# A change to a kernel

A Trainium2 kernel in Tile. Each change is traced through the code before it is run; then its result is given, and at the end why.

## The inputs

From the reference program:

~~~python
D_MODEL = 1024
BATCH = 1
SEQ = 512
DEPTH = 1
A_HEADS = 8
A_KV_HEADS = 2
A_HEAD_DIM = 64
IDX_HEADS = 8
IDX_DIM = 64
TOPK_MAX = 256
B_HEADS = 8
B_HEAD_DIM = 64
A_WIDTH = A_HEADS * A_HEAD_DIM
B_WIDTH = B_HEADS * B_HEAD_DIM
MIX_WIDTH = A_WIDTH + B_WIDTH
A_KV_WIDTH = A_KV_HEADS * A_HEAD_DIM
IDX_Q_WIDTH = IDX_HEADS * IDX_DIM
IN_SPLITS = (A_WIDTH, A_KV_WIDTH, A_KV_WIDTH, IDX_Q_WIDTH, IDX_DIM, IDX_HEADS,
             B_WIDTH, B_WIDTH, B_WIDTH, B_HEADS)
IN_COLS = sum(IN_SPLITS)
Q_BLOCK = 128
N_GROUPS = 4
EXPERTS_PER_GROUP = 8
N_EXPERTS = N_GROUPS * EXPERTS_PER_GROUP
TOPK_EXPERT = 2
D_FF_EXPERT = D_MODEL // 4
N_MOD = 6
EPS = 1e-6
GRID_W = 64
CTX_LEN = 256
N_ADA = 6
DIFF_HEADS = 8
DIFF_DH = 64
Q_W = 2 * DIFF_HEADS * DIFF_DH
K_W = 2 * DIFF_HEADS * DIFF_DH
V_W = DIFF_HEADS * 2 * DIFF_DH
ATTN_OUT = V_W
Q_BLK = 128
ROPE_BASE = 10000.0
SGU_CHUNK = 128
SGU_GROUPS = 8
SGU_W = 1024
SGU_GROUP_W = SGU_W // SGU_GROUPS
Z_W = 2 * SGU_W
PEER_HEADS = 8
def setup_inputs(seed=0):
    out = dict(first_inputs(seed))
    for name, value in second_inputs(seed + 1).items():
        if name != "x":
            out[name + "_2"] = value
    return out
def setup_inputs(seed=0):
    import zlib
    import numpy as np
    out = dict(_drawn_inputs(seed))
    spreads = {}
    factors = {'g_out_a': 6.637,
     'g_out_b': 6.79,
     'g_ffn': 6.056,
     'b_group': 8.0,
     'b_router': 6.998,
     'g_final': 3.298,
     'g_pre_mix_2': 6.171,
     'g_post_mix_2': 8.0,
     'g_pre_ffn_2': 2.774,
     'g_post_ffn_2': 64.0,
     'b_gate_2': 8.0,
     'lambda_q1_2': 4.559,
     'lambda_k1_2': 3.015,
     'lambda_q2_2': 8.0,
     'lambda_k2_2': 8.0,
     'subln_g_2': 50.168,
     'sgu_ln_g_2': 21.702,
     'sgu_ln_b_2': 21.769,
     'sgu_b_2': 21.757}
    for name, (base, spread) in spreads.items():
        noise = np.random.default_rng([zlib.crc32(name.encode()), seed]).standard_normal(out[name].shape)
        drawn = base * np.exp(spread * noise) if base else spread * noise
        out[name] = __import__('jax').numpy.asarray(drawn.astype(out[name].dtype))
    for name, factor in factors.items():
        out[name] = (out[name] * factor).astype(out[name].dtype)
    return out
~~~

## The kernel

This version passes the check below. Parts that the changes do not touch are left out, as marked.

~~~python
from contextlib import ExitStack
import numpy as np
import concourse.bass as bass
import concourse.bacc as bacc
import concourse.tile as tile
from concourse import mybir
from concourse.bass_utils import run_bass_kernel_spmd
F32 = mybir.dt.float32
F32R = mybir.dt.float32r
BF16 = mybir.dt.bfloat16
I32 = mybir.dt.int32
U32 = mybir.dt.uint32
# ... lines 13 to 15 left out
PSUM = bass.MemoryType.PSUM
# ... lines 17 to 20 left out
KC = 8
NEG = -1e30
SENT = -3e38
_COLS = [("c", 8), ("b_ada", 48), ("g_mix", 8), ("g_out", 8), ("g_ffn", 8), ("g_final", 8),
# ... lines 25 to 35 left out
def prep(x):
# ... lines 37 to 39 left out
    vec = {k: v[k].reshape(-1) for k in ("c", "b_ada", "g_mix", "g_ffn", "g_final", "c_2", "c_ctx_2", "b_ada_2",
# ... lines 41 to 45 left out
    a["w_ada"] = wtiles(v["w_ada"][0])
# ... lines 47 to 83 left out
    a["w_ada_2"] = wtiles(v["w_ada_2"][0])
# ... lines 85 to 117 left out
def emit(tc, nc, I, O, dbg=None):
    es = ExitStack()
# ... lines 120 to 122 left out
class Build:
    def __init__(self, tc, nc, I, O, es, dbg):
        self.tc, self.nc, self.I, self.O, self.es, self.dbg = tc, nc, I, O, es, dbg or {}
        self.lo_pool = 0
        self.cuts = 2
    def pool(self, name, bufs=1, **kw):
        return self.es.enter_context(self.tc.tile_pool(name=name, bufs=bufs, **kw))
# ... lines 130 to 132 left out
    def col(self, name, i=0, n=1):
        o = COL[name][0]
        return self.cols[:, o + i:o + i + n]
# ... lines 136 to 150 left out
    def rload(self, src, width=256, kc=KC):
        pool, k = self.turn_of(self.raw, self.nraw)
        self.nraw += 1
        raw = pool.tile([128, kc, width], F32, name="raw", tag="raw", bufs=k)
        self.nc.sync.dma_start(raw, src)
        return raw
    def parts(self, raw, width=256, kc=KC):
# ... lines 158 to 163 left out
        for i in range(self.cuts):
            sl = slice(i * n, i * n + n)
            nc.scalar.copy(hi[:, sl], raw[:, sl])
            (nc.vector, nc.vector if i == 0 else nc.gpsimd, nc.gpsimd)[self.lo_pool].tensor_tensor(
                lo[:, sl], raw[:, sl], hi[:, sl], op=ALU.subtract)
# ... lines 169 to 171 left out
    def mm3(self, ps, lh, ll, rh, rl, kc=KC, first=True, last=True):
        mm = self.nc.tensor.matmul
        for k in range(kc):
            mm(ps, lh(k), rh(k), start=first and k == 0, stop=False)
            mm(ps, lh(k), rl(k), start=False, stop=False)
            mm(ps, ll(k), rh(k), start=False, stop=last and k == kc - 1)
    def rstd_bc(self, src, n, pool, psum, eps=1e-6, width=D):
        nc = self.nc
        acc = pool.tile([128, n], F32, name="rs_acc", tag="s2k", bufs=self.nsk)
        for k in range(KC):
            if k == 0:
                nc.scalar.activation(acc, src[:, 0], AF.Square)
            else:
                sq = pool.tile([128, n], F32, name="rs_sq", tag="s2k", bufs=self.nsk)
# ... lines 186 to 188 left out
        ps = psum.tile([128, 512], F32, name="mm")
        for b in range(nb):
            nc.tensor.matmul(ps[:, b:b + 1], acc[:, b * 128:(b + 1) * 128], self.ones[:, 0:1], start=True, stop=True)
        r = pool.tile([128, nb], F32, name="rs_r", bufs=2)
        nc.scalar.activation(r, ps[:, :nb], AF.Sqrt, bias=self.eps6[:, 0:1], scale=1.0 / width)
        nc.vector.reciprocal(r, r)
        pb = psum.tile([128, 512], F32, name="mm")
# ... lines 196 to 210 left out
    def rows_out(self, i, cols, wk, **kw):
        nc = self.nc
        p = self.ps.tile([128, 512], F32, name="mm")
        n = 128 * len(cols)
        for j, c in enumerate(cols):
            nc.tensor.transpose(p[:KC, 128 * j:128 * j + 128], c, self.ident)
        s = wk.tile([KC, n], F32, name=f"rows{i}", **kw)
        nc.vector.tensor_copy(s, p[:KC, :n])
        for j in range(len(cols)):
            nc.sync.dma_start(self.rowd[i + j].rearrange("(k n) -> k n", k=KC), s[:, 128 * j:128 * j + 128])
    def row_of(self, dst, i):
        self.nc.sync.dma_start(dst, self.rowd[i:i + 1].to_broadcast([128, D]))
    def rows2(self, wk):
        A = wk.tile([128, 2, KC], F32, name="A46")
        for i, (c, g) in enumerate(((16, "g_post_mix_2"), (40, "g_post_ffn_2"))):
            self.nc.vector.tensor_tensor(A[:, i], self.mod2[:, c:c + 8, 0], self.col(g, 0, 8), op=ALU.mult)
        self.rows_out(2, [A[:, 0], A[:, 1]], wk)
    def flip(self, x, pool, bufs=2):
# ... lines 229 to 233 left out
    def run(self):
        nc, I, tc = self.nc, self.I, self.tc
# ... lines 236 to 257 left out
        self.mod = self.cp.tile([128, 48], F32, name="mod")
# ... lines 259 to 265 left out
        if first > 0:
            nc.sync.dma_start(self.mod, I["mod"])
            nc.sync.dma_start(self.mod2, I["mod2"])
        self.pes = ExitStack()
        if first <= 2:
            xes = ExitStack()
            xp = xes.enter_context(tc.tile_pool(name="xp", bufs=1, side="right"))
# ... lines 273 to 275 left out
            wes, hes = ExitStack(), ExitStack()
            self.nraw = self.nhl = 0
            self.raw = [(wes.enter_context(tc.tile_pool(name="raw", bufs=1, reuse_waits="tile")), 3)]
            self.hilo = [(hes.enter_context(tc.tile_pool(name="hilo", bufs=1, reuse_waits="tile")), 2)]
# ... lines 280 to 282 left out
            mes = ExitStack()
            self.wk2a = mes.enter_context(tc.tile_pool(name="wk2a", bufs=1, side="right", reuse_waits="tile"))
# ... lines 285 to 289 left out
            else:
                mes.close()
                xes.close()
        else:
# ... lines 294 to 296 left out
            with ExitStack() as st:
                wk = st.enter_context(tc.tile_pool(name="tmp0", bufs=1, reuse_waits="tile"))
                pw = st.enter_context(tc.tile_pool(name="tmp0p", bufs=1, space=PSUM))
# ... lines 300 to 304 left out
        self.pes.close()
        if last >= 3:
            self.peer()
    def open_psum(self):
        self.ps = self.pes.enter_context(self.tc.tile_pool(name="ps", bufs=3, space=PSUM, reuse_waits="tile"))
    def ada_parts(self, pq, w, cs, r, first, last):
        nc = self.nc
        raw = self.rload(w)
        for k in range(2):
            for q in range(4):
                nc.tensor.matmul(pq[32 * q:32 * q + 32], cs[:, 4 * k + q, 31 - r:63 - r], raw[:, 4 * k + q],
                                 start=first and k == 0, stop=last and k == 1, tile_position=(0, 32 * q))
    def ada_join(self, pq, wk, bname, mod, runs, tile=None):
        nc, V = self.nc, mod.shape[-1]
        s = wk.tile([128, 256], F32, name="ada_s", tag="s2k", bufs=self.nsk)
        nc.scalar.copy(s, pq)
        for j in range(2):
            ps = tile() if tile else self.ps.tile([128, 512], F32, name="mm")
            nc.tensor.matmul(ps[:, :32], s[:, j * 128:(j + 1) * 128], self.sel[:, :32], start=True, stop=True)
            r = 0
            for t0, n in runs:
                o = COL[bname][0] + 2 * t0
                for v in range(V):
                    nc.vector.tensor_tensor(mod[:, 2 * t0:2 * (t0 + n), v].rearrange("p (t j) -> p t j", j=2)[:, :, j],
                                            ps[:, 16 * v + r:16 * v + r + n],
                                            self.cols[:, o:o + 2 * n].rearrange("p (t j) -> p t j", j=2)[:, :, j], op=ALU.add)
                r += n
    def modulate(self, src, rs, A, B, n, pool, hh, hl, keep=None):
        nc = self.nc
        for k in range(KC):
            t = pool.tile([128, n], F32, name="md_t", tag="s2k", bufs=self.nsk)
# ... lines 336 to 338 left out
            else:
                f = pool.tile([128, n], F32, name="md_f", tag="s2k", bufs=self.nsk)
# ... lines 341 to 343 left out
    def slots(self):
# ... lines 345 to 347 left out
        zt = self.raw[0][0].tile([128, D], F32, name="zeros", tag="raw", bufs=3)
        self.nraw += 1
        nc.gpsimd.memset(zt, 0.0)
        nc.sync.dma_start(self.ydr[self.XB:].rearrange("(a p) d -> p a d", p=128), zt.unsqueeze(1).to_broadcast([128, 9, D]))
    def attention1(self):
        nc, tc, I, hh, hl = self.nc, self.tc, self.I, self.hh, self.hl
        self.nsk = 12
        ctx = ExitStack()
        with ctx:
            ps = self.ps = ctx.enter_context(tc.tile_pool(name="ps1", bufs=2, space=PSUM, reuse_waits="tile"))
            pw = ctx.enter_context(tc.tile_pool(name="ps1b", bufs=1, space=PSUM, reuse_waits="tile"))
            wk = ctx.enter_context(tc.tile_pool(name="wk1", bufs=1, reuse_waits="tile"))
# ... lines 360 to 367 left out
            pq = pw.tile([128, 512], F32, name="pq", bufs=1)[:, :256]
            cs = wk.tile([128, KC, 63], F32, name="silu_c")
            nc.gpsimd.memset(cs, 0.0)
            nc.scalar.activation(cs[:, :, 31], self.col("c", 0, 8), AF.Silu)
            mod = self.mod.unsqueeze(2)
# ... lines 373 to 381 left out
            pw0 = [ps.tile([128, 512], F32, name="mm") for _ in range(2)]
            for h in range(4):
                for r in range(2):
                    self.ada_parts(pq, I["w_ada"][4 * r + h], cs, r, r == 0, r == 1)
                if h == 0:
                    raw = self.rload(I["w_idx"][0], 80)
                    wi = []
                    for k in (0, 4):
                        wi.append([wk.tile([128, 4, 80], F32R, name=n, tag="q", bufs=12) for n in ("wih", "wil")])
                        self.split(*wi[-1], raw[:, k:k + 4])
                    w0 = self.wload(I["w_in"][0])
                self.ada_join(pq, wk, "b_ada", mod, [(h, 1), (4 + h, 1)], lambda: pw.tile([128, 512], F32, name="tr", bufs=2))
                k2 = slice(2 * h, 2 * h + 2)
                nc.vector.scalar_tensor_tensor(A[:, k2], self.mod[:, 8 + 2 * h:10 + 2 * h], 1.0,
                                               self.col("g_mix", 2 * h, 2), op0=ALU.add, op1=ALU.mult)
                for k in range(2 * h, 2 * h + 2):
                    a, c = A[:, k:k + 1], self.mod[:, k:k + 1]
                    f = wk.tile([128, T], F32, name="md_f", tag="s2k", bufs=self.nsk)
# ... lines 400 to 408 left out
            nc.scalar.activation(self.sc2, self.col("c_2", 0, 8), AF.Silu)
            cs2 = wk.tile([128, KC, 63], F32, name="silu_c2")
            nc.gpsimd.memset(cs2, 0.0)
            nc.scalar.activation(cs2[:, :, 31], self.col("c_2", 0, 8), AF.Silu)
            nc.scalar.activation(cs2[:, :, 47], self.col("c_ctx_2", 0, 8), AF.Silu)
            H = lambda k: hh[:, k]
            L = lambda k: hl[:, k]
            def fm(w, m, M=128):
                p = ps.tile([128, 512], F32, name="mm")
# ... lines 418 to 434 left out
            iwbf = wk.tile([128, T], F32, name="iwbf", tag="s2k", bufs=self.nsk)
# ... lines 436 to 451 left out
            for b in range(1, NB):
                n = 128 * (b + 1)
                sc = wk.tile([128, 512], F32, name="score", tag="s2k", bufs=self.nsk)
                score[b] = sc
                for h in range(8):
                    g = ps.tile([128, 512], F32, name="mm")
# ... lines 458 to 462 left out
                    rl = wk.tile([128, 512], F32, name="relu", tag="s2k", bufs=self.nsk)
# ... lines 464 to 473 left out
            for t in range(2):
                wh, wl = self.wload(I["w_in"][2 + t])
                for b in range(NB):
                    p = ps.tile([128, 512], F32, name="mm")
# ... lines 478 to 485 left out
            p = fm(w, 128)
            avt = wk.tile([128, T], F32, name="avt", tag="s2k", bufs=self.nsk)
            nc.scalar.copy(avt, p)
            pt = pw.tile([128, 512], F32, name="tr", bufs=2)
            for b in range(NB):
                nc.tensor.transpose(pt[:, b * 128:(b + 1) * 128], avt[:, b * 128:(b + 1) * 128], self.ident)
            nc.vector.tensor_copy(av, pt.rearrange("p (b c) -> p b c", b=NB))
            fb = wk.tile([1, 8], F32, name="fb")
            nc.sync.dma_start(fb, I["b_forget"])
            pf = pw.tile([128, 512], F32, name="tr", bufs=2)
            nc.tensor.matmul(pf[:, :8], self.ones[0:1, :], fb, start=True, stop=True)
            fbb = wk.tile([128, 8], F32, name="fbb")
            nc.vector.tensor_copy(fbb, pf[:, :8])
            f = wk.tile([128, NB, 8], F32, name="f")
            nc.vector.tensor_tensor(f, iwt[:, :, 8:16], fbb.unsqueeze(1).to_broadcast([128, NB, 8]), op=ALU.add)
            e = wk.tile([128, NB, 8], F32, name="fe")
            nc.scalar.activation(e, f, AF.Abs)
            nc.scalar.activation(e, e, AF.Exp, scale=-1.0)
            nc.scalar.activation(e, e, AF.Ln, bias=1.0)
            nc.vector.tensor_scalar_min(f, f, 0.0)
            nc.vector.tensor_sub(f, f, e)
            self.dump("lf", f)
            pf = pw.tile([128, 512], F32, name="tr", bufs=2)
            for b in range(NB):
                for b2 in range(b + 1):
                    nc.tensor.matmul(pf[:, b * 8:(b + 1) * 8], self.tri if b2 == b else self.ones, f[:, b2],
                                     start=b2 == 0, stop=b2 == b)
            cum = wk.tile([128, NB, 8], F32, name="cum")
            nc.vector.tensor_copy(cum, pf[:, :32].rearrange("p (b c) -> p b c", b=NB))
            cr = [wk.tile([128, NB, 2, 4, 32], BF16, name="cr", tag="s2k", bufs=self.nsk) for _ in range(2)]
            for g in range(2):
                nc.gpsimd.memset(cr[g], 0.0)
                nc.vector.memset(cr[g][:, :, :, :, :6], 1.0)
            for i in range(3):
                for g in range(2):
                    q, k, c = cr[g][:, :, 0, :, 3 + i], cr[g][:, :, 1, :, i], cum[:, :, 4 * g:4 * g + 4]
                    nc.vector.tensor_copy(q, c)
                    nc.vector.tensor_scalar_mul(k, q, -1.0)
                    if i < 2:
                        nc.vector.tensor_sub(c, c, q)
            crt = []
            for g in range(2):
                pc = pw.tile([128, 1024], BF16, name="trb", tag="tr", bufs=2)
                for s in range(2):
                    for b in range(NB):
                        nc.tensor.transpose(pc[:, (s * NB + b) * 128:(s * NB + b + 1) * 128],
                                            cr[g][:, b, s].rearrange("p h c -> p (h c)"), self.identb)
# ... lines 533 to 544 stand in the diff
                                self.ada_join(pq, wk, "b_ada", mod, [(t0, t - t0 + 1)])
                            else:
                                self.ada_join(pq, wk, "b_ada_2", self.mod2, [(t0, t - t0 + 1)])
            def forget(j):
                w = self.wload(I["w_in"][7 + j])
                p = fm(w, 0)
                q = [both(p, i) for i in range(2)]
                yield
                p = fm(w, 128)
                ks = [self.stacked(p, i, qtile("ks")) for i in range(2)]
                yield
                def extra(b, i, lg, n):
                    r0 = 32 * (2 * (j % 2) + i)
                    c6 = crt[j // 2][r0:r0 + 6]
                    nc.tensor.matmul(lg[:, :n], c6[:, b * 128:(b + 1) * 128], c6[:, 512:512 + n], start=False, stop=False)
                    nc.tensor.matmul(lg[:, n - 128:n], self.identb, self.causb, start=False, stop=True)
                V = lambda i, s: bv[:, s, 128 * j + 64 * i:128 * j + 64 * i + 64]
                yield q, ks, extra, V, 4 + j
            def sparse(j):
                if j % 2 == 0:
                    self.wq = self.wload(I["w_in"][5 + j // 2])
                p = fm(self.wq, 128 * (j % 2))
                q = [both(p, i) for i in range(2)]
                yield
                yield
                g = j // 2
                def extra(b, i, lg, n):
                    nc.tensor.matmul(lg[:, :n], al[:, 2 * j + i], al[:, 11 - b:12].rearrange("p b c -> p (b c)"),
                                     start=False, stop=False)
                    nc.tensor.matmul(lg[:, :n], self.identb, self.amask[b][:, :n] if b else self.causb, start=False, stop=True)
                yield q, [ak[g]] * 2, extra, lambda i, s: av[:, s, 64 * g:64 * g + 64], j
            def logits(u, b):
                q, ks, extra, _, _ = u
                n = 128 * (b + 1)
                N = max(n, 256)
                bs = slice(b * 128, (b + 1) * 128)
                rs = wk.tile([128, 2], F32, name="at_rs", bufs=4)
                P = []
                for i in range(2):
                    lg = pw.tile([128, 512], F32, name="lg", bufs=2)
                    nc.tensor.matmul(lg[:, :N], q[i][0][:, bs], ks[i][:, :N], start=True, stop=False)
                    nc.tensor.matmul(lg[:, :N], q[i][1][:, bs], ks[i][:, :N], start=False, stop=False)
                    extra(b, i, lg, n)
                    nm = wk.tile([128, 1], F32, name="at_nm", bufs=4)
                    nc.vector.tensor_reduce(nm, lg[:, :n], axis=AX.X, op=ALU.max, negate=True)
                    x = wk.tile([128, 512], F32, name="at_P", tag="s2k", bufs=self.nsk)
                    nc.scalar.activation(x[:, :n], lg[:, :n], AF.Exp, bias=nm, accum_out=rs[:, i:i + 1])
# ... lines 592 to 596 left out
            def turn(b, P):
                n = 128 * (b + 1)
                PT = []
                for i in range(2):
                    pt = pw.tile([128, 512], F32, name="tr", bufs=2)
                    for s in range(b + 1):
                        nc.tensor.transpose(pt[:, s * 128:(s + 1) * 128], P[i][:, s * 128:(s + 1) * 128], self.ident)
                    x = wk.tile([128, NB, 128], F32, name="at_PT", tag="s2k", bufs=self.nsk)
                    (nc.scalar.copy if i else nc.vector.tensor_copy)(x[:, :b + 1].rearrange("p b c -> p (b c)"), pt[:, :n])
                    PT.append(x)
                return PT
            def values(n, u, b, PT):
                _, _, _, V, c = u
                pv = bank[:, 128 * (n % 2):128 * (n % 2) + 128]
                for s in range(b + 1):
                    for i in range(2):
                        nc.tensor.matmul(pv[64 * i:64 * i + 64], V(i, s), PT[i][:, s], start=s == 0, stop=s == b)
                bs = slice(b * 128, (b + 1) * 128)
                nc.scalar.activation(oT[:, c, bs], pv, AF.Copy, scale=self.col("g_out", c))
                if c % 4 == 0:
                    nc.scalar.activation(sq[:, c // 4, bs], pv, AF.Square)
                else:
                    x = wk.tile([128, 128], F32, name="o_s1", bufs=1)
                    nc.scalar.activation(x, pv, AF.Square)
                    nc.gpsimd.tensor_tensor(sq[:, c // 4, bs], sq[:, c // 4, bs], x, op=ALU.add)
                if c == 3:
                    self.split(hh[:, c, bs], hl[:, c, bs], oT[:, c, bs])
                    p = ps.tile([128, 512], F32, name="mm")
                    for i in range(2):
                        nc.tensor.matmul(p[:, i:i + 1], sq[:, i, bs], self.ones[:, 0:1], start=True, stop=True)
                    nc.vector.tensor_copy(self.ro[:, b], p[:, :2])
            gens = [forget(j) for j in range(4)] + [sparse(j) for j in range(4)]
            for _ in range(2):
                next(gens[0])
            self.ro = self.cp.tile([128, NB, 2], F32, name="ro")
            old, new, n = None, None, 0
            for j, gen in enumerate(gens):
                u = next(gen)
                for b in range(NB):
                    if j == 0 and b:
                        m = 128 * (b + 1)
                        sc = score[b]
                        for r in range(16):
                            m8 = wk.tile([128, 8], F32, name="m8", bufs=2)
                            nc.vector.max(m8, sc[:, :m])
                            nc.vector.match_replace(sc[:, :m], m8, sc[:, :m], SENT)
                        nc.vector.tensor_scalar(self.amask[b][:, :m], sc[:, :m], -2e38, NEG, op0=ALU.is_gt, op1=ALU.mult)
                    P = logits(u, b)
                    if j + 1 < len(gens) and b < 2:
# ... lines 646 to 652 stand in the diff
                        for c in (4, 5, 6, 7) if b == 0 else (0, 1):
                            self.split(hh[:, c], hl[:, c], oT[:, c])
                    if new:
                        PT = turn(new[2], new[3])
                    if old:
                        values(*old)
                    if j == 7 and b == 2:
                        self.split(hh[:, 2], hl[:, 2], oT[:, 2])
                    old = (new[0], new[1], new[2], PT) if new else None
                    new = (n, u, b, P)
                    n += 1
            PT = turn(new[2], new[3])
            values(*old)
            values(new[0], new[1], new[2], PT)
            self.lo_pool = 0
            nc.gpsimd.tensor_scalar(self.ro, self.ro, 1.0 / 512, 1e-6, op0=ALU.mult, op1=ALU.add)
            nc.gpsimd.tensor_tensor(self.ro, self.ro, self.phalf, op=ALU.pow)
            self.dump("mod", self.mod)
    def out1(self, wes, hes, first, last):
        nc, I, ps, hh, hl = self.nc, self.I, self.ps, self.hh, self.hl
        wk = self.wk2a
        pes = ExitStack()
        pw = pes.enter_context(self.tc.tile_pool(name="ps1c", bufs=1, space=PSUM, reuse_waits="tile"))
        gm = wk.tile([128, 2 * D], F32, name="gate_m", tag="row", bufs=1)
        part = lambda i: gm[:, D + 288 * i:D + 288 * i + 288].rearrange("p (k n) -> p k n", k=KC)
        wr, wa = part(0), part(1)
        nc.sync.dma_start(wr, I["w_rt"])
        br = wk.tile([1, 36], F32, name="br")
        nc.sync.dma_start(br, I["b_rt"])
        self.mc = wk.tile([128, 318], F32, name="mc")
        nc.sync.dma_start(self.mc, I["moe_cst"])
        self.mx = wk.tile([32, 161], F32, name="mx")
        nc.sync.dma_start(self.mx, I["moe_exp"])
        self.logits = wk.tile([128, NB, 36], F32, name="lg")
        self.r2, rr = {}, {}
        A = wk.tile([128, KC], F32, name="A2")
        nc.vector.scalar_tensor_tensor(A, self.mod[:, 32:40], 1.0, self.col("g_ffn", 0, 8), op0=ALU.add, op1=ALU.mult)
        self.A2, B = A, self.mod[:, 24:32]
        nc.vector.tensor_tensor(wa, wr, A.unsqueeze(2).to_broadcast([128, KC, 36]), op=ALU.mult)
        nc.vector.tensor_tensor(wr, wr, B.unsqueeze(2).to_broadcast([128, KC, 36]), op=ALU.mult)
        pr = ps.tile([128, 512], F32, name="mm")
        nc.tensor.matmul(pr[:, :36], self.ones[0:1, :], br, start=True, stop=False)
        for k in range(KC):
            nc.tensor.matmul(pr[:, :36], self.ones, wr[:, k], start=False, stop=k == KC - 1)
        wc = wr[:, 0]
        nc.vector.tensor_copy(wc, pr[:, :36])
        s2 = wk.tile([128, NB, 2], F32, name="x1_ss")
        def route(b, half):
            xs = self.x[:, b, half * 512:half * 512 + 512]
            t = wk.tile([128, D], F32, name="x1w", tag="r4", bufs=4)
            nc.scalar.activation(t[:, :512], xs, AF.Square, accum_out=s2[:, b, half:half + 1])
            if half:
                r = wk.tile([128, 1], F32, name="nm_r1", bufs=4)
                nc.vector.tensor_tensor(r, s2[:, b, 0:1], s2[:, b, 1:2], op=ALU.add)
                nc.scalar.activation(r, r, AF.Sqrt, bias=self.eps6[:, 0:1], scale=1.0 / D)
                nc.vector.reciprocal(r, r)
                self.r2[b] = r
            pt = pw.tile([128, 512], F32, name="tr", bufs=2)
            for c in range(4):
                nc.tensor.transpose(pt[:, c * 128:(c + 1) * 128], xs[:, c * 128:(c + 1) * 128], self.ident)
            xT = t[:, 512:].rearrange("p (k t) -> p k t", k=4)
            nc.scalar.copy(t[:, 512:], pt)
            pr = ps.tile([128, 512], F32, name="mm")
            for k in range(4):
                nc.tensor.matmul(pr[:, :36], xT[:, k], wa[:, 4 * half + k], start=k == 0, stop=k == 3)
            lg = self.logits[:, b]
            if half == 0:
                nc.vector.tensor_copy(lg, pr[:, :36])
            else:
                nc.vector.tensor_tensor(lg, lg, pr[:, :36], op=ALU.add)
                nc.vector.scalar_tensor_tensor(lg, lg, r, wc, op0=ALU.mult, op1=ALU.add)
        if first == 0:
            self.row_of(gm[:, :D], 0)
            for half in range(2):
                w = [self.wload(I["w_out"][2 * half + i]) for i in range(2)]
                cs = slice(half * 512, half * 512 + 512)
                for b in range(NB):
                    bs = slice(b * 128, (b + 1) * 128)
                    if half == 0:
                        ro = wk.tile([128, 2], F32, name="ro", bufs=4)
                        nc.vector.reciprocal(ro, self.ro[:, b])
                        nc.vector.tensor_mul(ro[:, 0:1], ro[:, 0:1], self.ro[:, b, 1:2])
                        rr[b] = ro
                    p = []
                    for g in range(2):
                        p.append(pw.tile([128, 512], F32, name="op", bufs=3))
                        for i in range(2):
                            self.mm3(p[g][:, i * 256:(i + 1) * 256], lambda k: hh[:, 4 * g + k, bs], lambda k: hl[:, 4 * g + k, bs],
                                     lambda k: w[i][0][:, 4 * g + k], lambda k: w[i][1][:, 4 * g + k], kc=4)
                    t = wk.tile([128, 512], F32, name="x1t", bufs=2)
                    nc.scalar.copy(t, p[1])
                    nc.vector.scalar_tensor_tensor(t, p[0], rr[b][:, 0:1], t, op0=ALU.mult, op1=ALU.add)
                    nc.vector.scalar_tensor_tensor(t, t, rr[b][:, 1:2], gm[:, cs], op0=ALU.mult, op1=ALU.mult)
                    nc.vector.tensor_add(self.x[:, b, cs], self.x[:, b, cs], t)
                    if b:
                        route(b - 1, half)
# ... lines 749 to 754 stand in the diff
                route(b, 0)
                route(b, 1)
            self.context()
        else:
            self.context()
        self.dump("x1", self.x)
        hes.close()
        wes.close()
        pes.close()
    def experts1(self, mes):
        nc, tc, I, ps, hh, hl = self.nc, self.tc, self.I, self.ps, self.hh, self.hl
        wk = self.wk2a
        mc, mx = self.mc, self.mx
        e32, thr, b18, w4, i256 = mc[:, 0:32], mc[:, 32:40], mc[:, 40:58], mc[:, 58:62], mc[:, 62:318]
        XB, ydr = self.XB, self.ydr
        ctx = ExitStack()
        with ctx:
            pw = ctx.enter_context(tc.tile_pool(name="ps2b", bufs=1, space=PSUM, reuse_waits="tile"))
            wb = ctx.enter_context(tc.tile_pool(name="wk2b", bufs=1, reuse_waits="tile"))
            ves = ExitStack()
            wv = ves.enter_context(tc.tile_pool(name="wk2v", bufs=1, reuse_waits="tile"))
            self.nch = 0
            self.mid = None
            def weights(*loads):
                ws = [[] for _ in loads]
                for j in range(3 * len(loads)):
                    n, i = (j % 4, j // 4) if len(loads) == 4 else (j // 3, j % 3)
                    w = (wb if self.nch // 6 % 2 else wv).tile([128, 4, 512], F32, name="w", bufs=6)
                    loads[n](w.rearrange("p a n -> p (a n)"), I[f"w_moe{i}"])
                    ws[n].append(w)
                    self.nch += 1
                return ws
            def fixed(e):
                return lambda w, src: nc.sync.dma_start(w, src[e * 128:(e + 1) * 128])
            first = [weights(fixed(n), fixed(n + 1)) for n in (0, 2)]
            lg = self.logits
            gl = lg[:, :, 0:4]
            t = lambda name, *sh: wk.tile([128] + list(sh), F32, name=name)
            bc = lambda x, *sh: x.to_broadcast([128] + list(sh))
            TT, TS, TR = nc.vector.tensor_tensor, nc.vector.tensor_scalar, nc.vector.tensor_reduce
            STT = nc.vector.scalar_tensor_tensor
            gm = t("gm", NB)
            TR(gm, gl, axis=AX.X, op=ALU.max)
            gd = t("gd", NB, 4)
            TT(gd, gl, bc(gm.unsqueeze(2), NB, 4), op=ALU.subtract)
            gw = t("gw", NB, 4)
            TS(gw, gd, 0.0, None, op0=ALU.is_equal)
            w4b = bc(w4.unsqueeze(1), NB, 4)
# ... lines 803 to 806 left out
            TT(oh, w4b, bc(g1.unsqueeze(2), NB, 4), op=ALU.is_equal)
            es_ = t("es", NB, 4, 8)
            TT(es_, lg[:, :, 4:36].rearrange("p b (g e) -> p b g e", g=4), bc(oh.unsqueeze(3), NB, 4, 8), op=ALU.mult)
# ... lines 810 to 820 left out
            TT(eid, eid, bc(g8.unsqueeze(2), NB, 2), op=ALU.add)
            E = wk.tile([128, NB, 2, 32], BF16, name="E")
            TT(E, bc(e32.unsqueeze(1).unsqueeze(1), NB, 2, 32), bc(eid.unsqueeze(3), NB, 2, 32), op=ALU.is_equal)
            Es = wk.tile([128, NB, 32], BF16, name="Es")
            after = TT(Es, E[:, :, 0], E[:, :, 1], op=ALU.add)
            pp = ps.tile([128, 512], F32, name="mm")
# ... lines 827 to 836 left out
            TT(px, E, bc(pp[:, 64:192].rearrange("p (b e) -> p b e", b=NB).unsqueeze(2), NB, 2, 32), op=ALU.mult)
# ... lines 838 to 849 left out
            A, B = self.A2, self.mod[:, 24:32]
# ... lines 851 to 873 left out
            def block(hT, ws, store, midway=None):
                m = 128 // len(ws)
                pg_ = ps.tile([128, 512], F32, name="mm")
                for k in range(KC):
                    if k == 4 and midway:
                        midway()
                    for i, w in enumerate(ws):
                        sl = slice(m * i, m * i + m)
                        mm = nc.tensor.matmul(pg_[sl], hT[:, k, sl], w[k // 4][:, k % 4], start=k == 0, stop=k == KC - 1,
                                              tile_position=(0, m * i))
                        if k == 0 and i == 0 and self.mid:
                            tc.add_manual_dep(mm.ins, self.mid.ins.name, mybir.DependencyInfo(
                                mybir.DependencyClass.NoSync, mybir.DependencyReason.DATA), reason="buffers free early")
                            self.mid = None
                    if k == 3 and midway:
                        self.mid = mm
                a = wb.tile([128, 256], F32, name="act", bufs=1)
                nc.scalar.activation(a, pg_[:, :256], AF.Silu)
# ... lines 892 to 899 left out
                    py = pw.tile([128, 512], F32, name="py", bufs=2)
# ... lines 901 to 907 left out
            def gather(col):
                return lambda w, src: nc.gpsimd.indirect_dma_start(out=w, out_offset=None, in_=src,
                                                                   in_offset=bass.IndirectOffsetOnAxis(ap=col, axis=0))
# ... lines 911 to 928 left out
            pk = ps.tile([128, 512], F32, name="mm")
# ... lines 930 to 993 left out
            for i in range(3):
                px = wk.tile([128, NB, 2, 32], F32, name="px", tag="px", bufs=2)
                v = t(f"look{i}", NB, 2)
                TT(px, E, bc(tbx[:, i].unsqueeze(1).unsqueeze(1), NB, 2, 32), op=ALU.mult)
# ... lines 998 to 1040 left out
            ves.close()
# ... lines 1042 to 1056 left out
    def context(self):
        nc, I, mod, wk = self.nc, self.I, self.mod2, self.wk2a
        TT, TS = nc.vector.tensor_tensor, nc.vector.tensor_scalar
        self.A3 = wk.tile([128, KC, 2], F32, name="A3")
        nc.vector.scalar_tensor_tensor(self.A3, mod[:, 8:16, :], 1.0,
                                       self.col("g_pre_mix_2", 0, 8).unsqueeze(2).to_broadcast([128, KC, 2]),
# ... lines 1063 to 1068 left out
        pl = self.ps.tile([128, 512], F32, name="mm")
# ... lines 1070 to 1079 left out
        ps = self.ps.tile([128, 512], F32, name="mm")
        for i in range(2):
            sq = new("c_sq")
            nc.scalar.activation(sq, ct[i], AF.Square)
            for k in range(4):
                nc.tensor.matmul(ps[:, :256], self.ones, sq[:, k], start=i + k == 0, stop=i == 1 and k == 3)
        rs = wk.tile([128, 512], F32, name="c_rs", tag="x1t", bufs=2)[:, :256]
        nc.scalar.activation(rs, ps[:, :256], AF.Sqrt, bias=self.eps6[:, 0:1], scale=1.0 / D)
        nc.vector.reciprocal(rs, rs)
        self.hcd = self.dr.tile([2, 128, KC, 256], F32, name="hcd")
        for i in range(2):
            x = ct[i]
            TT(x, x, rs.unsqueeze(1).to_broadcast([128, 4, 256]), op=ALU.mult)
            hi, lo = new("c_hi", F32R), new("c_lo", F32R)
            for j in range(4):
                k = 4 * i + j
                a, c = self.A3[:, k:k + 1, 1], mod[:, k:k + 1, 1]
# ... lines 1097 to 1101 left out
    def context_head(self, mes):
        pre = mes.enter_context(self.tc.tile_pool(name="pre", bufs=1, side="right", reuse_waits="tile"))
# ... lines 1104 to 1106 left out
        self.raw, self.hilo, self.nraw, self.nhl, self.lo_pool = [(pre, 2)], [(pre, 1)], 0, 0, 1
        raw = [self.rload(self.I["w_v"][t]) for t in range(2)]
        w = self.parts(raw[0])
        self.v0 = self.context_values(w)
        self.ahead = raw[1]
    def context_values(self, w):
        p = self.ps.tile([128, 512], F32, name="mm")
# ... lines 1114 to 1118 left out
    def block2(self, mes, xes, first):
        nc, tc, I, ps, hh, hl = self.nc, self.tc, self.I, self.ps, self.hh, self.hl
        self.nsk = 4
        TT, TS = nc.vector.tensor_tensor, nc.vector.tensor_scalar
        STT = nc.vector.scalar_tensor_tensor
        mod = self.mod2
        ctx = ExitStack()
        with ctx:
            pool = lambda st, name, bufs=1, **kw: st.enter_context(tc.tile_pool(name=name, bufs=bufs, reuse_waits="tile", **kw))
            ps_tile = lambda: ps.tile([128, 512], F32, name="mm")
            if first == 2:
                self.context_head(mes)
            self.qes = ExitStack()
# ... lines 1132 to 1135 left out
            aes = ExitStack()
            hp = pool(aes, "hp3")
# ... lines 1138 to 1148 left out
            with ExitStack() as st:
# ... lines 1150 to 1158 left out
                for _ in range(2):
                    x = raw2.tile([128, 2, D], F32, name="gy2", tag="raw", bufs=2)
# ... lines 1161 to 1165 left out
                for b in range(NB):
# ... lines 1167 to 1183 left out
                    for k0, pt in self.flip(xs, pa):
                        f = wa.tile([128, 4, 128], F32, name="md_f", tag="x1t", bufs=2)
                        for k in range(4):
                            s_ = pt[:, k * 128:(k + 1) * 128]
                            if k % 2:
                                nc.scalar.activation(f[:, k], s_, AF.Identity, scale=A[:, k0 + k:k0 + k + 1, 0],
                                                     bias=mod[:, k0 + k:k0 + k + 1, 0])
                            else:
                                TS(f[:, k], s_, A[:, k0 + k:k0 + k + 1, 0], mod[:, k0 + k:k0 + k + 1, 0],
# ... lines 1193 to 1209 left out
                self.raw.append((raw2, 2))
# ... lines 1211 to 1221 left out
            mes.close()
            bes = ExitStack()
            self.raw = [(raw2, 2), (pool(bes, "raw2b"), 1)]
            self.hilo = [(pool(bes, "hilo2b"), 1), self.hilo[1]]
            with ExitStack() as st:
                wk = pool(st, "wk3s")
                self.nsk = 6
# ... lines 1229 to 1246 left out
                def ada_late(t):
                    raw = self.rload(I["w_ada_2"][t])
                    acc = wk.tile([128, 256], F32, name="ada_a", bufs=2)
                    TS(acc, raw[:, 0], self.sc2[:, 0:1], None, op0=ALU.mult)
                    for k in range(1, KC):
                        STT(acc, raw[:, k], self.sc2[:, k:k + 1], acc, op0=ALU.mult, op1=ALU.add)
# ... lines 1253 to 1255 left out
                for g in range(8):
# ... lines 1257 to 1260 left out
                    u = wk.tile([128, T], F32, name="u", tag="s2k", bufs=self.nsk)
# ... lines 1262 to 1266 left out
                    m = wk.tile([128, T], F32, name="mx", tag="s2k", bufs=self.nsk)
                    TT(m.rearrange("p (b c) -> p b c", b=NB), pm.rearrange("p (b c) -> p b c", b=NB),
                       bs[:, g].unsqueeze(1).to_broadcast([128, NB, 128]), op=ALU.add)
                    TT(m, m, u, op=ALU.mult)
                    self.split(sh[:, g], sl[:, g], m)
                for j in range(8):
# ... lines 1273 to 1275 left out
                    sg = wk.tile([128, T], F32, name="sg", tag="s2k", bufs=self.nsk)
                    nc.scalar.activation(sg, pg, AF.Sigmoid, bias=self.col("b_gate_2", 8 + j))
                    py = fm(w, 0, lambda k: sh[:, k], lambda k: sl[:, k])
                    t = wk.tile([128, T], F32, name="t1", tag="s2k", bufs=self.nsk)
# ... lines 1280 to 1282 left out
                TT(mod[:, 16:48, 0], late[:, 16:48], self.col("b_ada_2", 16, 32), op=ALU.add)
                self.rows2(wk)
            xes.close()
            with ExitStack() as st:
# ... lines 1287 to 1289 left out
                oes = ExitStack()
                gd = self.dr.tile([128, 4, T], F32, name="gd")
                gates = {}
                def gate(j, dst):
                    if j % 2 == 0:
                        gates[0] = self.wload(I["w_ga"][j // 2])
                    nc.scalar.activation(dst, fm(gates[0], 128 * (j % 2)), AF.Identity, bias=self.col("b_gate_2", j))
# ... lines 1297 to 1303 left out
                TS(g, self.col("subln_g_2"), float(1.0 - (0.8 - 0.6)), None, op0=ALU.mult)
# ... lines 1305 to 1314 left out
            bes.close()
            aes.close()
            self.raw[1] = (pool(self.qes, "raw2c"), 1)
            self.hilo[0] = (pool(self.qes, "hilo2c"), 1)
            with ExitStack() as st:
                wk = pool(st, "wk3y")
                pw = pool(st, "ps3y", space=PSUM)
                self.nsk = 5
                yh = wk.tile([128, KC, T], F32R, name="yh")
                yl = wk.tile([128, KC, T], F32R, name="yl")
                for j in range(8):
                    if j % 2 == 0:
                        w = self.wload(I["w_ba"][j // 2])
                    t = wk.tile([128, T], F32, name="t1", tag="s2k", bufs=self.nsk)
# ... lines 1329 to 1332 left out
                    else:
                        sg = wk.tile([128, T], F32, name="sg", tag="s2k", bufs=self.nsk)
# ... lines 1335 to 1347 left out
                oes.close()
                wes = ExitStack()
# ... lines 1350 to 1352 left out
                for b in range(NB):
# ... lines 1354 to 1357 left out
                    for half in range(2):
# ... lines 1359 to 1363 left out
                        sq = wk.tile([128, 512], F32, name="y_sq", tag="s2k", bufs=self.nsk)
# ... lines 1365 to 1377 left out
                wes.close()
# ... lines 1379 to 1384 left out
    def attn2(self, ps_tile, pool, kc, vc, rope, o, ss, fm, gate, gd):
        nc, tc, I, hh, hl = self.nc, self.tc, self.I, self.hh, self.hl
        TT, TS = nc.vector.tensor_tensor, nc.vector.tensor_scalar
        with ExitStack() as st:
            self.nsk = 4
# ... lines 1390 to 1392 left out
            def roped(p):
                x = wk.tile([128, T], F32, name="rp_x", tag="s2k", bufs=self.nsk)
                y = wk.tile([128, T], F32, name="rp_y", tag="s2k", bufs=self.nsk)
# ... lines 1396 to 1418 left out
            def logits(u, j, b):
# ... lines 1420 to 1423 left out
                for i in range(2):
                    lg = pw.tile([128, 1024], F32, name="lg2", bufs=2)
                    for c0, c1, k in ((0, 512, kk[i]), (512, 768, kc[:, 2 * j + i])):
                        nc.tensor.matmul(lg[:, c0:c1], q[i][0][:, bs], k, start=True, stop=False)
                        nc.tensor.matmul(lg[:, c0:c1], q[i][1][:, bs], k, start=False, stop=True)
# ... lines 1429 to 1439 left out
            def turn(P):
                PT = wk.tile([128, 6, 128], F32, name="a2PT", bufs=2)
                for c0, c1 in ((0, 4), (4, 6)):
                    pt = ps_tile()
                    for x in range(c0, c1):
                        nc.tensor.transpose(pt[:, (x - c0) * 128:(x - c0 + 1) * 128], P[:, x * 128:(x + 1) * 128], self.ident)
                    (nc.scalar.copy if c0 == 0 else nc.vector.tensor_copy)(
                        PT[:, c0:c1].rearrange("p a b -> p (a b)"), pt[:, :(c1 - c0) * 128])
                return PT
            def values(j, b, PT, r):
# ... lines 1450 to 1456 left out
                if j == 7:
                    self.rsqrt(ss[:, b], ss[:, b], 1.0 / 128)
                    TT(o[:, b], o[:, b], ss[:, b].unsqueeze(2).to_broadcast([128, 8, 128]), op=ALU.mult)
# ... lines 1460 to 1493 left out
    def peer_head(self, wk):
        nc, mod = self.nc, self.mod2
        self.A5 = wk.tile([128, KC], F32, name="A5")
        nc.vector.scalar_tensor_tensor(self.A5, mod[:, 32:40, 0], 1.0, self.col("g_pre_ffn_2", 0, 8), op0=ALU.add, op1=ALU.mult)
        self.htd = self.dr.tile([128, D], F32, name="htd")
    def peer_in(self, b, x, wk, pw):
        nc, mod = self.nc, self.mod2
# ... lines 1501 to 1503 left out
        for k0, pt in self.flip(xs, pw):
            f = wk.tile([128, 4, 128], F32, name="md_f", bufs=2)
            for k in range(4):
                s_ = pt[:, k * 128:(k + 1) * 128]
                a, c = self.A5[:, k0 + k:k0 + k + 1], mod[:, 24 + k0 + k:25 + k0 + k, 0]
# ... lines 1509 to 1522 left out
    def peer(self):
        nc, tc, I = self.nc, self.tc, self.I
        self.nsk = 6
        TT, TS, TR = nc.vector.tensor_tensor, nc.vector.tensor_scalar, nc.vector.tensor_reduce
        STT = nc.vector.scalar_tensor_tensor
        mod = self.mod2
# ... lines 1529 to 1531 left out
        ctx = ExitStack()
        with ctx:
            pool = lambda st, name, bufs=1, **kw: st.enter_context(tc.tile_pool(name=name, bufs=bufs, reuse_waits="tile", **kw))
# ... lines 1535 to 1544 left out
            with ExitStack() as st:
# ... lines 1546 to 1562 left out
                pq = [[(pu if h == 0 else pw).tile([128, 512], F32, name="pu" if h == 0 else "mm") for m in range(2)] for h in range(2)]
                for half in range(2):
                    for h in range(2):
                        for m in range(2):
                            query(w[h], pq[h][m], m, half)
                for h in range(8):
# ... lines 1569 to 1571 left out
                    for m in range(2):
                        p = pq[h][m] if h < 2 else query(w, pw.tile([128, 512], F32, name="mm"), m)
                        q = wk.tile([128, T], F32, name="pq", tag="s2k", bufs=3)
                        nc.scalar.copy(q, p)
                        sq = wk.tile([128, T], F32, name="pqs", tag="s2k", bufs=3)
# ... lines 1577 to 1602 left out
                    for i0, i1, n in ((0, 1, 16), (1, 4, 8), (4, 8, 4), (8, 16, 1)):
                        m = i1 - i0
                        TT(cd[:, :, c0:c0 + m * n].rearrange("p b (i j) -> p b i j", i=m),
                           vt[:, :, h, 0, i0:i1].unsqueeze(3).to_broadcast([128, NB, m, n]),
                           vt[:, :, h, 1, :n].unsqueeze(2).to_broadcast([128, NB, m, n]), op=ALU.add)
# ... lines 1608 to 1617 left out
                self.qes.close()
# ... lines 1619 to 1670 left out
                def decode(b):
# ... lines 1672 to 1680 left out
                    TT(gt, gt, gs.unsqueeze(2).to_broadcast([128, 8, 16]), op=ALU.mult)
# ... lines 1682 to 1706 left out
                    for s in range(2):
                        oh = wk.tile([128, 8, 16, 16], F32, name="poh")
                        for h in range(0, 8, 4):
                            hs, sh = slice(h, h + 4), [128, 4, 16, 16]
                            TT(oh[:, hs], ij[s][:, hs].unsqueeze(3).to_broadcast(sh),
                               i16.unsqueeze(1).unsqueeze(1).to_broadcast(sh), op=ALU.is_equal)
                            yield
                            TT(oh[:, hs], oh[:, hs], ixf[:, hs, s].unsqueeze(2).to_broadcast(sh), op=ALU.mult)
# ... lines 1715 to 1740 left out
                iota8 = self.iota.unsqueeze(1).unsqueeze(1).to_broadcast([128, 2, 4, 128])
                hot, G, A = {}, {}, {}
                def onehots(s):
                    if s < NS:
                        t0 = s % 32 * 4
                        hot[s] = wk.tile([128, 2, 4, 128], F32, name="o12", bufs=5)
                        TT(hot[s], iota8, gTs[s // 32][:, 1:3, t0:t0 + 4].unsqueeze(3).to_broadcast([128, 2, 4, 128]),
# ... lines 1748 to 1774 left out
                with tc.manual_schedule():
# ... lines 1776 to 1786 left out
                    for s in range(NS):
                        o = hot.pop(s)
                        pg = pw.tile([128, 512], F32, name="pg", tag=("pg", "mm", "ks")[s % 3], bufs=2)
# ... lines 1790 to 1834 left out
            with ExitStack() as st:
# ... lines 1836 to 1941 left out
    I = {k[3:]: nc.dram_tensor(k, a.shape, mybir.dt.from_np(a.dtype), kind="ExternalInput").ap() for k, a in arrays.items()}
# ... lines 1943 to 1947 left out
~~~

## The check

Each version is built for the chip and then run in the instruction-level simulator with its race detector on. The run must end, and the outputs must be finite and agree with the reference within bounds. A version can fail by a data race, a semaphore race, a deadlock, NaN or inf, wrong values, a read of memory that it has not written, or a refusal by the build. The simulator fills memory that was never written with NaN and refuses most reads of bytes that still belong to an earlier tile. Tile gives a tile its slot at its first write; tiles of one tag take their slots in the order in which the code first writes them, while other ready work may be reordered; a deadlock over slots is found when the kernel is built.

## Change 1, to the kernel above

~~~diff
--- before.py
+++ after.py
@@ -533,12 +533,12 @@
                 c6 = wk.tile([128, 1024], BF16, name=f"c6{g}")
                 nc.vector.tensor_copy(c6, pc)
                 crt.append(c6)
-            rest = [("w_ada_2", t) for t in range(8)] + [("w_ada", t) for t in range(8, 24)]
+            rest = [("w_ada_2", t) for t in range(8)] + [("w_ada", t) for t in range(8, 20)]
             def more(n):
                 for _ in range(n):
                     if rest:
                         name, t = rest.pop(0)
-                        t0, end = (8, t == 23) if name == "w_ada" else (0, t == 7)
+                        t0, end = (8, t == 19) if name == "w_ada" else (0, t == 7)
                         self.ada_parts(pq, I[name][t], cs if name == "w_ada" else cs2, t - t0, t == t0, end)
                         if end:
                             if name == "w_ada":
@@ -646,7 +646,7 @@
                         next(gens[j + 1])
                     more(1)
                     if n == 23:
-                        self.rows_out(0, [self.mod[:, 16:24], self.mod[:, 40:48]], wk, tag="s2k", bufs=self.nsk)
+                        self.rows_out(0, [self.mod[:, 16:24]], wk, tag="s2k", bufs=self.nsk)
                     if j == 6 and b == 0:
                         self.slots()
                     if j == 7 and b < 2:
@@ -749,6 +749,19 @@
                     if half == 0 and b == 2:
                         self.context()
                 route(NB - 1, half)
+            aes = ExitStack()
+            ao = aes.enter_context(self.tc.tile_pool(name="ada_o", bufs=1, reuse_waits="tile"))
+            self.raw = self.raw + [(ao, 1)]
+            c1 = ao.tile([128, KC, 63], F32, name="silu_c")
+            nc.gpsimd.memset(c1, 0.0)
+            nc.scalar.activation(c1[:, :, 31], self.col("c", 0, 8), AF.Silu)
+            pq = ps.tile([128, 512], F32, name="mm")[:, :256]
+            for r in range(4):
+                self.ada_parts(pq, I["w_ada"][20 + r], c1, r, r == 0, r == 3)
+            self.nsk = 1
+            self.ada_join(pq, ao, "b_ada", self.mod.unsqueeze(2), [(20, 4)])
+            self.rows_out(1, [self.mod[:, 40:48]], ao)
+            aes.close()
         elif first == 1:
             self.slots()
             for b in range(NB):
~~~

### Trace

1. The diff, in order.
 - `rest`: `w_ada` tiles 8..23 become 8..19, and the end test becomes `t == 19`. It touches `pq`, `self.mod` columns and the "raw" and "s2k" tags.
 - `rows_out(0, ...)` at `n == 23` keeps only `mod[:, 16:24]`, so it writes `rowd[0]` alone.
 - `out1`, `first == 0` branch, after both halves: new SBUF pool `ada_o`, `self.raw` gets a second entry, `c1` is [128, 8, 63], `pq` is an "mm" bank, four `ada_parts` run on tiles 20..23, `self.nsk = 1`, `ada_join` runs with `[(20, 4)]`, `rows_out(1, ...)` writes `rowd[1]`, and the pool closes.

2. Does the shortened attention accumulation still start and stop correctly? `more(1)` pops once per n. n=0..7 take `w_ada_2`, t=0..7. n=8 takes t=8, r=0, `first` true. n=14 takes t=14, r=6. n=19 takes t=19, r=11, `end` true, followed by a join over `[(8, 12)]`. `mod[:, 16:40]` is written from `ps[:, 0:12]`. Previously r reached 15; now rows 12..15 of each quadrant get sums of products with zero columns of `cs`. They are written and finite, so `s` holds no stale values.

3. Does the earlier join strand a slot? At n=19, j=4 and b=3, so `next(gens[j + 1])` does not run there. `fm` results have been consumed by `both` or `stacked` before each yield. The two "mm" tiles of the join are each read by a vector instruction before the next use. In "s2k", `ada_s` is first written after the two `at_P` tiles and before the two `at_PT` tiles, the same position as the n=7 join; 12 slots cover two P pairs, the PT pairs and this tile. Nothing is waited on by its own predecessor.

4. Who reads `mod[:, 16:40]` next? `rows_out(0, [self.mod[:, 16:24]])` at n=23 follows the n=19 join. In `out1`, `A` reads 32:40 and `B` reads 24:32; both lie below column 40. The `context` lines use `self.mod2`. The printed `self.dump("mod", self.mod)` would touch 40:48 early if it emits a read; likely it emits nothing in a normal build, but the body of `dump` is left out.

5. Is `rowd[1]` read before it is written? The only printed row read in `out1` is `self.row_of(gm[:, :D], 0)`. The row-1 read is in left-out lines of a later phase. `rows_out(1, [one col])` gives n=128, j=0, and writes `self.rowd[1]` from `s[:, 0:128]`, [8, 128] rearranged as k by n. This matches what the old j=1 wrote from columns 128:256. The new write precedes `experts1` in program order, and the tracked accesses order the read behind it.

6. `c1`: does the accumulation find the right rows? `memset` fills all 8×63, then `activation` writes column 31 of each k. For r=0 the slice is 31:63 and the silu value sits at index 0; for r=3 it is 28:60 and the index is 3. Row r therefore carries tile 20+r. gpsimd and scalar both write SBUF here, with fp32 on both sides. GpSimd touches no PSUM in this block.

7. `pq` as an "mm" tile: do the column tiles break one another's accumulation? Per r, k=0 and k=1 write quadrants q=0..3, with `start` only at r=0, k=0, once per quadrant. The Trainium skill's PSUM page limits a `first_mm` clear to the bank's written 32-partition quadrants, so the start in q=1 leaves q=0 alone. All use K=128, so they differ in column tile rather than row tile. M=32 fills each quadrant, and `nc.scalar.copy(s, pq)` reads 128 written partitions by 256 written columns.

8. "mm" slots in `out1`: `open_psum` gives 3. First writes run: last `pr` of `route(3, 1)`, `pq`, join j=0, join j=1, transpose bank. `pq` takes one slot and needs no other "mm" before its stop. The join tile j=0 follows `copy(s, pq)`; j=1 can take `pr`'s old slot after its vector read; the `rows_out` tile takes `pq`'s slot after the scalar copy. No cycle. PSUM banks remain 3 "mm", 2 "tr" and 3 "op" = 8, with no new PSUM pool.

9. Join arithmetic: `self.mod.unsqueeze(2)` is [128, 48, 1], V=1. t0=20 and n=4 select `mod[:, 40:48, 0]`, viewed as 4 by 2. `ps[:, 0:4]` pairs with b_ada columns 40:48. j=0 fills the even columns, j=1 the odd ones, so all eight are written before the transpose. The vector add has one PSUM input and a 4-byte output.

10. Raw loads: `self.raw` now has entries with 3 and 1 buffers. `turn_of` is left out, but `rload` unpacks (pool, k), and `block2` also builds two-entry lists. Whichever pool is chosen, each raw tile is read by eight matmuls and then free; even one slot for four loads would progress. After `aes.close()` the list still names the closed pool. No printed `rload` follows before `context_head` replaces the list.

11. Pool nesting and space. Left side: `raw` (wes), `hilo` (hes), then `ada_o`; closing runs `aes`, `hes`, `wes`, last opened first. `wk2a` is on the right. `ada_o` holds 8192 (raw) + 2016 (c1) + 1024 (`ada_s`, nsk=1) + 512 (`rows1`), about 11.7 KB. `experts1` later places twelve 8 KiB `w` tiles, 96 KiB, where raw (24 KiB) and hilo (32 KiB) stood; 56 + 12 is well below that. `reuse_waits="tile"` covers the final DMA from `rows1`.

12. Does `self.nsk = 1` or a released constant bite? `block2` sets 4 and `peer` sets 6; printed `experts1` lines use no "s2k". `self.sel` is read in `ada_join` after the attention pools closed; its allocation is in left-out lines, so its lifetime is not shown. `self.cols` and `self.eps6` are still read in `out1`.

13. Weighing: the riskiest new access is the late fill of `mod[:, 40:48]` and `rowd[1]`. It is closed by `rows_out(1, [self.mod[:, 40:48]], ao)` standing before `experts1`. The late read of `self.sel` remains the unseen part. No printed line yields a failure, so the forecast is that the version passes.

Verdict before the run: it passes the check (chance of passing: 82 in 100).

### Result

The version passed the check.

## Why change 1 passed

A near version produced NaN or inf:

~~~text
NonfiniteError: mm_2813 has 1024 nan elements, 50%
~~~

From that version to this one:

~~~diff
--- before.py
+++ after.py
@@ -647,5 +647,5 @@
                     more(1)
                     if n == 23:
-                        self.rows_out(0, [self.mod[:, 16:24], self.mod[:, 40:48]], wk, tag="s2k", bufs=self.nsk)
+                        self.rows_out(0, [self.mod[:, 16:24]], wk, tag="s2k", bufs=self.nsk)
                     if j == 6 and b == 0:
                         self.slots()
@@ -761,4 +761,5 @@
             self.nsk = 1
             self.ada_join(pq, ao, "b_ada", self.mod.unsqueeze(2), [(20, 4)])
+            self.rows_out(1, [self.mod[:, 40:48]], ao)
             aes.close()
         elif first == 1:
~~~

The easiest place to break is the read of `self.mod[:, 40:48]` at `n == 23`. With `rest` ending at `w_ada` tile 19, the join in attention covers `[(8, 12)]`, so it writes only `mod[:, 16:40]`. Columns 40:48 are first written in `out1`, by `self.ada_join(pq, ao, "b_ada", self.mod.unsqueeze(2), [(20, 4)])`.

The near version still passed both slices to `rows_out(0, ...)` in attention, before that write. Each slice is transposed into `p[:KC, 128 * j:128 * j + 128]`. The second one alone gives 8 × 128 = 1024 NaN elements, and the copy reads `p[:KC, :256]`, 8 × 256 = 2048 elements. That is the message's "1024 nan elements, 50%". The message names only the bank `mm_2813`, so its identity as this `rows_out` tile is likely.

Here attention sends out only `self.mod[:, 16:24]`, complete since the join at n = 19. `self.rows_out(1, [self.mod[:, 40:48]], ao)` stands after the late join, which fills the even columns with j = 0 and the odd ones with j = 1. It writes `rowd[1]`, the row that the old j = 1 wrote, before `experts1`.

The deciding rule comes from the check's statement: memory never written holds NaN. What a chip would do with the near version is not run.

The trace in hindsight. Steps 2, 4 and 9 decide it: the attention join stops at column 40, the row sent out at n = 23 ends at column 24, and the late join fills 40:48. Step 5 shows that `rows_out(1, ...)` writes `rowd[1]` just as the old second transpose did. The trace does not say outright that keeping the second slice at `n == 23` would give NaN, though steps 2 and 9 imply it. Steps 4, 5, 10 and 12 touched left-out lines: `dump`, the later read of row 1, `turn_of` and the lifetime of `self.sel`. The pass settles these for this build in the simulator, along with the slot order of step 8 and the space of step 11.

To carry over. When part of an accumulated table is computed later, list the columns that the earlier join still writes, and check that each read of the remaining columns, including slices bundled into a shared call, comes after the late write.
